# PSUM bank choice for the key/value low-rank norm factor inside the first gate GEMM of the gated MLA block

A Trainium2 kernel in Tile, reviewed for correctness before it was run.

## The reference

~~~python
import jax, jax.numpy as jnp
from jax import lax
import numpy as np
D_MODEL = 2048
BATCH = 1
SEQ = 512
DEPTH = 1
N_HEADS = 16
QK_NOPE_DIM = 128
QK_ROPE_DIM = 64
QK_HEAD_DIM = QK_NOPE_DIM + QK_ROPE_DIM
V_HEAD_DIM = 128
Q_LORA_RANK = 512
KV_LORA_RANK = 512
ROPE_THETA = 10000.0
Q_BLOCK = 128
POOL_WINDOWS = (2, 4, 8, 16)
POOL_GROUPS = 4
POOL_GROUP_DIM = D_MODEL // 8
POOL_WIDTH = POOL_GROUPS * POOL_GROUP_DIM
N_BRANCHES = 2
D_FF = (8 * D_MODEL + 3 * 256 - 1) // (3 * 256) * 256
EPS = 1e-6
IN_SPLITS = (Q_LORA_RANK, KV_LORA_RANK, QK_ROPE_DIM, POOL_WIDTH, N_BRANCHES * D_MODEL)
D_IN = sum(IN_SPLITS)
kernel_name = "hybrid_pool_mla_gated_block"
def rmsnorm(x, g):
    x32 = x.astype(jnp.float32)
    inv = lax.rsqrt(jnp.mean(x32 * x32, axis=-1, keepdims=True) + EPS)
    return (x32 * inv).astype(x.dtype) * g
def apply_rope(t, positions):
    half = QK_ROPE_DIM // 2
    inv_freq = ROPE_THETA ** (-jnp.arange(half, dtype=jnp.float32) / half)
    ang = positions.astype(jnp.float32)[..., None] * inv_freq
    cos = jnp.cos(ang)[:, :, None, :]
    sin = jnp.sin(ang)[:, :, None, :]
    t32 = t.astype(jnp.float32)
    t1, t2 = t32[..., :half], t32[..., half:]
    out = jnp.concatenate([t1 * cos - t2 * sin, t2 * cos + t1 * sin], axis=-1)
    return out.astype(t.dtype)
def causal_multiscale_pool(u):
    B, S, _ = u.shape
    ug = u.reshape(B, S, POOL_GROUPS, POOL_GROUP_DIM)
    cs = jnp.cumsum(ug.astype(jnp.float32), axis=1)
    cs = jnp.pad(cs, ((0, 0), (1, 0), (0, 0), (0, 0)))
    t = jnp.arange(S)
    outs = []
    for g, w in enumerate(POOL_WINDOWS):
        cs_g = cs[:, :, g]
        lo = jnp.maximum(t + 1 - w, 0)
        window_sum = cs_g[:, t + 1] - cs_g[:, lo]
        count = (t + 1 - lo).astype(jnp.float32)
        outs.append(window_sum / count[None, :, None] - ug[:, :, g].astype(jnp.float32))
    return jnp.stack(outs, axis=2).astype(u.dtype)
def causal_block_attention(q, k, v):
    B, S, H, Dq = q.shape
    nb = S // Q_BLOCK
    qb = q.reshape(B, nb, Q_BLOCK, H, Dq).transpose(1, 0, 2, 3, 4)
    kpos = jnp.arange(S)
    scale = QK_HEAD_DIM ** -0.5
    def one_block(args):
        i, qi = args
        s = jnp.einsum('bqhd,bkhd->bhqk', qi, k, preferred_element_type=jnp.float32) * scale
        qpos = i * Q_BLOCK + jnp.arange(Q_BLOCK)
        mask = kpos[None, :] <= qpos[:, None]
        s = jnp.where(mask[None, None], s, -jnp.inf)
        p = jax.nn.softmax(s, axis=-1).astype(v.dtype)
        return jnp.einsum('bhqk,bkhd->bqhd', p, v)
    out = lax.map(one_block, (jnp.arange(nb), qb))
    return out.transpose(1, 0, 2, 3, 4).reshape(B, S, H, v.shape[-1])
def setup_inputs(seed: int = 0) -> dict:
    key = jax.random.key(seed)
    ks = jax.random.split(key, 24)
    def w(k, shape, fan_in):
        return jax.random.normal(k, shape, jnp.float32) * fan_in ** -0.5
    def gain(k, shape):
        return 1.0 + 0.02 * jax.random.normal(k, shape, jnp.float32)
    L = DEPTH
    return {
        "x": jax.random.normal(ks[0], (BATCH, SEQ, D_MODEL), jnp.float32),
        "positions": jnp.broadcast_to(jnp.arange(SEQ, dtype=jnp.int32), (BATCH, SEQ)),
        "attn_norm_g": gain(ks[1], (L, D_MODEL)),
        "w_in": w(ks[2], (L, D_MODEL, D_IN), D_MODEL),
        "b_gate": 0.02 * jax.random.normal(ks[3], (L, N_BRANCHES * D_MODEL), jnp.float32),
        "q_a_norm_g": gain(ks[4], (L, Q_LORA_RANK)),
        "w_q_b": w(ks[5], (L, Q_LORA_RANK, N_HEADS * QK_HEAD_DIM), Q_LORA_RANK),
        "kv_a_norm_g": gain(ks[6], (L, KV_LORA_RANK)),
        "w_kv_b": w(ks[7], (L, KV_LORA_RANK, N_HEADS * (QK_NOPE_DIM + V_HEAD_DIM)), KV_LORA_RANK),
        "q_norm_g": gain(ks[8], (L, QK_HEAD_DIM)),
        "k_norm_g": gain(ks[9], (L, QK_HEAD_DIM)),
        "w_attn_o": w(ks[10], (L, N_HEADS * V_HEAD_DIM, D_MODEL), N_HEADS * V_HEAD_DIM),
        "w_pool_grp": w(ks[11], (L, POOL_GROUPS, POOL_GROUP_DIM, POOL_GROUP_DIM), POOL_GROUP_DIM),
        "pool_scale": gain(ks[12], (L, POOL_GROUPS, POOL_GROUP_DIM)),
        "w_pool_o": w(ks[13], (L, POOL_WIDTH, D_MODEL), POOL_WIDTH),
        "w_out": w(ks[14], (L, D_MODEL, D_MODEL), D_MODEL),
        "ffn_norm_g": gain(ks[15], (L, D_MODEL)),
        "w_ffn_gate": w(ks[16], (L, D_MODEL, D_FF), D_MODEL),
        "w_ffn_up": w(ks[17], (L, D_MODEL, D_FF), D_MODEL),
        "w_ffn_down": w(ks[18], (L, D_FF, D_MODEL), D_FF),
    }
def reference(x, positions, attn_norm_g, w_in, b_gate, q_a_norm_g, w_q_b, kv_a_norm_g, w_kv_b,
              q_norm_g, k_norm_g, w_attn_o, w_pool_grp, pool_scale, w_pool_o, w_out,
              ffn_norm_g, w_ffn_gate, w_ffn_up, w_ffn_down):
    B, S, _ = x.shape
    offsets = list(np.cumsum(IN_SPLITS)[:-1])
    for l in range(DEPTH):
        h = rmsnorm(x, attn_norm_g[l])
        proj = h @ w_in[l]
        c_q, c_kv, k_rope, u_pool, gate_logits = jnp.split(proj, offsets, axis=-1)
        gates = jax.nn.sigmoid(gate_logits + b_gate[l])
        g_pool, g_attn = gates[..., :D_MODEL], gates[..., D_MODEL:]
        pooled = causal_multiscale_pool(u_pool)
        pooled = jnp.einsum('bsgc,gcd->bsgd', pooled, w_pool_grp[l]) * pool_scale[l]
        y_pool = pooled.reshape(B, S, POOL_WIDTH) @ w_pool_o[l]
        q = (rmsnorm(c_q, q_a_norm_g[l]) @ w_q_b[l]).reshape(B, S, N_HEADS, QK_HEAD_DIM)
        kv = (rmsnorm(c_kv, kv_a_norm_g[l]) @ w_kv_b[l]).reshape(B, S, N_HEADS, QK_NOPE_DIM + V_HEAD_DIM)
        k_nope, v = kv[..., :QK_NOPE_DIM], kv[..., QK_NOPE_DIM:]
        k_rope_h = jnp.broadcast_to(k_rope[:, :, None, :], (B, S, N_HEADS, QK_ROPE_DIM))
        k = jnp.concatenate([k_nope, k_rope_h], axis=-1)
        q = rmsnorm(q, q_norm_g[l])
        k = rmsnorm(k, k_norm_g[l])
        q = jnp.concatenate([q[..., :QK_NOPE_DIM], apply_rope(q[..., QK_NOPE_DIM:], positions)], axis=-1)
        k = jnp.concatenate([k[..., :QK_NOPE_DIM], apply_rope(k[..., QK_NOPE_DIM:], positions)], axis=-1)
        attn = causal_block_attention(q, k, v)
        y_attn = attn.reshape(B, S, N_HEADS * V_HEAD_DIM) @ w_attn_o[l]
        mixed = g_pool * y_pool + g_attn * y_attn
        x = x + mixed @ w_out[l]
        h2 = rmsnorm(x, ffn_norm_g[l])
        x = x + (jax.nn.silu(h2 @ w_ffn_gate[l]) * (h2 @ w_ffn_up[l])) @ w_ffn_down[l]
    return x
_drawn_inputs = setup_inputs
def setup_inputs(seed=0):
    import zlib
    import numpy as np
    out = dict(_drawn_inputs(seed))
    spreads = {}
    factors = {'attn_norm_g': 5.137,
     'b_gate': 8.0,
     'q_a_norm_g': 23.265,
     'kv_a_norm_g': 23.655,
     'q_norm_g': 21.419,
     'k_norm_g': 22.076,
     'pool_scale': 16.274,
     'ffn_norm_g': 14.948}
    for name, (base, spread) in spreads.items():
        noise = np.random.default_rng([zlib.crc32(name.encode()), seed]).standard_normal(out[name].shape)
        drawn = base * np.exp(spread * noise) if base else spread * noise
        out[name] = __import__('jax').numpy.asarray(drawn.astype(out[name].dtype))
    for name, factor in factors.items():
        out[name] = (out[name] * factor).astype(out[name].dtype)
    return out
~~~

## The kernel before

This version deadlocked:

~~~text
DeadlockException: Deadlock detected!
Tile wsp_1914 (needed by I-1915, InstTensorCopy from kernel.py::129) is waiting for a slot of tag 'wsp' (without tag= or offset=, a tile's tag is its name) of pool 'stage' (bufs=5); all of that tag's slots are held by wsp_1781, wsp_1800, wsp_1815, wsp_1858, wsp_1883.
Tile psd_1888 (needed by I-1889, InstMatmult from kernel.py::222) is waiting for a slot of tag 'd' of pool 'psum' (bufs=1); all of that tag's slots are held by psd_1870.
Tile raw_1937 (needed by I-1938, InstDMACopy from kernel.py::138) is waiting for a slot of tag 'raw' (without tag= or offset=, a tile's tag is its name) of pool 'stage' (bufs=3); all of that tag's slots are held by raw_1784, raw_1818, raw_1886.
Tile raw_2308 (needed by I-2309, InstDMACopy from kernel.py::339) is waiting for a slot of tag 's' of pool 'slots' (bufs=36); all of that tag's slots are held by T_1230, T_1300, T_1320, T_1338, T_1919, T_1942, T_1960, T_1963, T_2058, T_2079, T_2097, T_2100, T_2157, T_2175, T_2190, T_2193, hT_140, hT_148, hT_157, hT_167, hT_174, hT_200, hT_220, hT_245, hT_267, hT_292, hT_314, hT_339, hT_361, hT_384, hT_405, hT_428, raw_2243, raw_2245, raw_2248, s_90.
If the tiles on a line above must be live at the same time, raise bufs= for their tag or give some of them another tag.
  line 1257, in kernel: with tile.TileContext(nc) as tc:
~~~

Parts that the change does not touch are left out, as marked.

~~~python
import math
from contextlib import ExitStack
import concourse.bass as bass
import concourse.tile as tile
from concourse import mybir
from concourse._compat import with_exitstack
F32 = mybir.dt.float32
F32R = mybir.dt.float32r
I32 = mybir.dt.int32
AF = mybir.ActivationFunctionType
ALU = mybir.AluOpType
AX = mybir.AxisListType
S = 512
NT = S // 128
D = 2048
KT = D // 128
NH = 16
NPAIR = NH // 2
D_FF = 5632
FT = D_FF // 128
HT = FT // 2
EPS = 1e-6
QK = 192
NEG = -1.0e36
WINDOWS = (2, 4, 8, 16)
V_G1, V_GQA, V_GKVA, V_BG, V_PS, V_G2, V_GQ, V_GK = 0, 16, 20, 24, 56, 64, 80, 81
N_VEC = 82
RAW_BUFS, WSP_BUFS = 3, 5
WS_BUFS = 5
WARM = 8
FILLS = (2, 1, 2, 1, 2, 1, 1, 6)
# ... lines 32 to 94 left out
def hybrid_block(ctx, tc, xT, pos, wcq, wckv, wkr, wu, wgp0, wgp, wga, wga3, wgrp, wpo, wq, wkv, wao, wo,
# ... lines 96 to 99 left out
    const = ctx.enter_context(tc.tile_pool(name="const", bufs=1))
    slots = ctx.enter_context(tc.tile_pool(name="slots", bufs=36))
    dram = ctx.enter_context(tc.tile_pool(name="dram", bufs=1, space=bass.MemoryType.DRAM))
    psum = ctx.enter_context(tc.tile_pool(name="psum", bufs=2, space=bass.MemoryType.PSUM))
    phase = ExitStack()
    keep_ctx = ExitStack()
    keep = keep_ctx.enter_context(tc.tile_pool(name="keep", bufs=1))
    stage = phase.enter_context(tc.tile_pool(name="stage", bufs=1))
    work = phase.enter_context(tc.tile_pool(name="work", bufs=1))
    SETS = ("aacc", "bbcd")
    BANKS = {"a": 2, "b": 2, "c": 3, "d": 1}
    def slot(dt=F32, name="s"):
        return slots.tile([128, 2, 512], dt, name=name, tag="s")
    def ps(tag):
        return psum.tile([128, 512], F32, name="ps" + tag, tag=tag, bufs=BANKS[tag])
    def tmp(w=512):
        return work.tile([128, 528], F32, name="tmp", tag="tmp", bufs=6)[:, :w]
    def pair_tile():
        return work.tile([128, 256], F32, name="pt", tag="pt", bufs=2)
    def rope_tile():
        return work.tile([128, NT, 128], F32, name="rt", tag="rt", bufs=2)
    ntag = [0]
    def small(shape, bufs=1, tag=None):
# ... lines 123 to 125 left out
        return const.tile(shape, F32, name=tag, tag=tag, bufs=bufs)
# ... lines 127 to 134 left out
    def load_unit(u):
        u.raw = stage.tile([128, 1024], F32, name="raw", tag="raw", bufs=RAW_BUFS)
        r = u.raw[:, :u.n]
        nc.sync.dma_start(r, u.ap.rearrange("p a n -> p (a n)"))
    def split_piece(p):
        p.t = stage.tile([128, 2, 512], F32R, name="wsp", tag="wsp", bufs=WSP_BUFS)
# ... lines 141 to 205 left out
    posi = const.tile([128, NT], I32, name="posi")
# ... lines 207 to 247 left out
    HK = KT // 2
    LO, HI = slice(0, 256), slice(256, 512)
# ... lines 250 to 285 left out
    T = {}
# ... lines 287 to 309 left out
    ORDER, FIRST = (1, 5, 6, 2, 7, 3, 4), (1, 5, 2, 6, 7, 3, 4)
    LOADS = ("11", "s1", "12", "s3", "22")
    NEED = {1: 1, 5: 2, 6: 2, 2: 3, 7: 4, 3: 4, 4: 5}
    depth, nraw = [WS_BUFS], [0]
    def raw_tile():
        nraw[0] += 1
        if depth[0] < WS_BUFS and nraw[0] % 7 >= 4:
            return fast[0].tile([128, 1024], F32, name="raw", tag="raw", bufs=3)
# ... lines 318 to 328 left out
    class Macro:
# ... lines 330 to 365 left out
        def fold(self, o, bank):
            u = fast[0].tile([128, 256], F32, name="u", tag="u", bufs=2)
            act.copy(out=u, in_=bank[:, HI])
            dve.tensor_tensor(out=o, in0=bank[:, LO], in1=u, op=ALU.add)
        def post(self, i):
# ... lines 371 to 373 left out
            elif i == 5:
                self.p5 = fast[0].tile([128, 512], F32, name="p5", tag="p5", bufs=1)
# ... lines 376 to 379 left out
            elif i == 2:
                self.gu = fast[0].tile([128, 2, 512], F32, name="gu", tag="gu", bufs=2)
# ... lines 382 to 393 left out
    def wide(name):
        return fast[0].tile([128, 2, 512], F32, name=name, tag="w", bufs=1)
    def split_unit(src, early=False):
        if early:
            h, l = (slot(F32R, "ws0").rearrange("p a n -> p (a n)") for _ in range(2))
        else:
            r = fast[0].tile([128, 2, 1024], F32R, name="ws", tag="ws", bufs=depth[0])
# ... lines 401 to 451 left out
    class Plain:
# ... lines 453 to 470 left out
        def post(self, u):
            if u < self.nu - 1:
                return
            for a in range(2):
                o = fast[0].tile([128, 2, 512], F32, name="gu", tag="gu", bufs=2)
# ... lines 476 to 479 left out
    hT = []
    xacc, lrsq = slot(), slot()
    xacc = xacc[:, 0, :]
    xk = {}
# ... lines 484 to 497 left out
    LR_d = dram.tile([16, 128, 2, 512], F32, name="LR_d")
# ... lines 499 to 516 left out
    inv_bc = small([128, 512], tag="bc")
    s_q, s_kv = small([128, NT]), small([128, NT])
    def x_factor():
        run, post = token_sums(t4, xacc, "b")
# ... lines 521 to 526 left out
    bc_prepare, bc_run = token_bc(inv_bc, invx, "b")
    def low_rank_factor(s, ssq, tag):
        run, post = token_sums(s, ssq, tag)
        r = small([128, NT])
# ... lines 531 to 551 left out
    gemm([wcq[0, 0][:, 0:1], wcq[0, 0][:, 1:2]] + units_of(wcq, 0, 8)[1:], h_of, SETS[0],
         low_rank_post(cq, lrsq[:, 0, :], V_GQA), ahead=make_h,
         hooks={k: (lambda k=k: prog.item(lambda: square_sum(xacc, xk[k - 1], k == 1))) for k in range(1, KT - 1)})
    prog.item(lambda: [square_sum(xacc, xk[k], False) for k in (KT - 2, KT - 1)])
# ... lines 556 to 644 left out
    gemm(units_of(wu, 0, 8), h_of, SETS[0], pool_post(0), hooks={
        1: x_factor,
        3: lambda: low_rank_factor(s_q, lrsq[:, 0, :], "b"),
        5: lambda: prog.item(bc_prepare),
        7: lambda: prog.item(bc_run),
# ... lines 650 to 652 left out
    groups = {6: lambda: group_product(0, "bb"), 8: lambda: group_product(1, "bb"), 11: lambda: group_product(2, "bb"),
              14: lambda: group_product(3, "bb")}
    gemm(units_of(wckv, 0, 8), h_of, SETS[0], low_rank_post(ckv, lrsq[:, 1, :], V_GKVA), hooks=groups)
    G_d = [dram.tile([KT, 128, 512], F32, name=f"G{i}_d") for i in range(2)]
    P_d = dram.tile([KT, 128, 512], F32, name="P_d")
    A_d = dram.tile([KT, 128, 512], F32, name="A_d")
# ... lines 659 to 665 left out
    tabq, tabk_ = keep.tile([128, NT, 128], F32, name="tabq", tag="tabq", bufs=1), []
    posf = small([128, NT])
    kr = keep.tile([128, NT, 64], F32, name="kr", tag="kr", bufs=1)
# ... lines 669 to 765 left out
    def norm_terms():
# ... lines 767 to 769 left out
        for c in range(4):
            s = s_q if c < 2 else s_kv
            dve.tensor_tensor(out=nA[:, :, c], in0=s, in1=s, op=ALU.mult)
            dve.tensor_scalar(out=nA[:, :, c], in0=nA[:, :, c], scalar1=1.0 / QK, scalar2=None, op0=ALU.mult)
            if c < 2:
                dve.tensor_scalar(out=nC[:, :, c], in0=s, scalar1=1.0 / QK ** 0.5, scalar2=None, op0=ALU.mult)
                dve.memset(nB[:, :, c], EPS)
            else:
                dve.tensor_copy(nC[:, :, c], s)
                dve.tensor_scalar(out=nB[:, :, c], in0=kss, scalar1=1.0 / QK, scalar2=EPS, op0=ALU.mult, op1=ALU.add)
    class Pair:
        def __init__(self, p):
            self.p = p
            self.wq = [x for u in range(2) for x in Unit(wq[p, u], 768, 384).pieces]
            self.wk = Unit(wkv[p, 0], 1024, 512).pieces
            self.wv = Unit(wkv[p, 1], 1024, 512).pieces
            self.tq, self.tk = {}, {}
            self.st = {}
    def heads(ap):
        return ap.rearrange("p (n d) -> p n d", n=2)
    def norm_chain(P, rows, c0):
        ss, inv, scl = (x[:, rows, c0:c0 + 2] for x in (P.ss, P.inv, P.scl))
        pool.tensor_tensor(out=ss, in0=ss, in1=nA[:, rows, c0:c0 + 2], op=ALU.mult)
        pool.tensor_tensor(out=ss, in0=ss, in1=nB[:, rows, c0:c0 + 2], op=ALU.add)
        n = rows.stop - rows.start
        pool.tensor_tensor(out=inv, in0=ss, in1=mhalf[:, 0:2 * n].rearrange("p (t n) -> p t n", n=2), op=ALU.pow)
        pool.tensor_tensor(out=scl, in0=inv, in1=nC[:, rows, c0:c0 + 2], op=ALU.mult)
    def q_item(P, t):
        tok = slice(t * 128, (t + 1) * 128)
        box = []
        def run():
            box.append(ps("a"))
            for k in range(4):
                mm3(box[0][:, 0:384], cq[k][:, 0, tok], cq[k][:, 1, tok], P.wq[k].h(slice(0, 384)),
                    P.wq[k].l(slice(0, 384)), k == 0, k == 3)
        def post():
            if t == 0:
                P.ss, P.inv, P.scl = (small([128, NT, 4], bufs=2, tag=n) for n in ("ss", "inv", "scl"))
            b3 = heads(box[0][:, 0:384])
            P.tq[t] = pair_tile()
            if t == 0:
                P.qr = rope_tile()
            dve.tensor_copy(heads(P.tq[t]), b3[:, :, 0:128])
            for h in range(2):
                act.activation(out=junk[0][:, 0:192], in_=b3[:, h, :], func=AF.Square, accum_out=P.ss[:, t, h:h + 1])
            rope(heads(P.qr[:, t, :]), b3[:, :, 128:192], tabq[:, t, :], 2)
            if t == NT - 1:
                norm_chain(P, slice(0, NT), 0)
        prog.item(run, P.wq, [(0, post)])
    def tr_item(P, t, src, c):
        tok = slice(t * 128, (t + 1) * 128)
        box = []
        def run():
            box.append(ps("c"))
            for j in range(2):
                pe.transpose(box[0][:, j * 128:(j + 1) * 128], src[t][:, j * 128:(j + 1) * 128], ident)
        def post():
            if t == 0 and c == 0:
                P.Nh, P.Nl = [slot(F32R, "Qh"), None], [slot(F32R, "Ql"), None]
            elif t == 0:
                P.Nh[1], P.Nl[1] = slot(F32R, "Kh"), slot(F32R, "Kl")
            split(P.Nh[c][:, :, tok], P.Nl[c][:, :, tok], heads(box[0][:, 0:256]), vcol(V_GQ + c))
        prog.item(run, (), [(0, post)])
    def rope_item(P, c):
        box = []
        def run():
            box.append(ps("c"))
            src = P.kr if c else P.qr
            for t in range(NT):
                pe.transpose(box[0][:, t * 128:(t + 1) * 128], src[:, t, :], ident)
        def post():
            b = box[0]
            lo, hi = slice(0, 64), slice(64, 128)
            r = slot(F32R, "R")
            act.copy(out=r[lo, 0, :], in_=b[lo])
            act.copy(out=r[hi, 1, :], in_=b[hi])
            if c == 0:
                P.QR = r
                dve.tensor_tensor(out=r[hi, 0, :], in0=b[lo], in1=r[lo, 0, :].bitcast(F32), op=ALU.subtract)
                dve.tensor_tensor(out=r[lo, 1, :], in0=b[hi], in1=r[hi, 1, :].bitcast(F32), op=ALU.subtract)
            else:
                P.KR = r
                P.KL = work.tile([128, 512], F32R, name="kl", tag="kl", bufs=2)
                dve.tensor_tensor(out=P.KL[lo], in0=b[lo], in1=r[lo, 0, :].bitcast(F32), op=ALU.subtract)
                dve.tensor_tensor(out=P.KL[hi], in0=b[hi], in1=r[hi, 1, :].bitcast(F32), op=ALU.subtract)
                act.copy(out=r[hi, 0, :], in_=b[lo])
                act.copy(out=r[lo, 1, :], in_=b[hi])
        prog.item(run, (), [(0, post)])
    def k_item(P, t):
        tok = slice(t * 128, (t + 1) * 128)
        box = []
        def run():
            box.append(ps("a"))
            for k in range(4):
                w, c = P.wk[k // 2], slice(k % 2 * 256, (k % 2 + 1) * 256)
                mm3(box[0][:, 0:256], ckv[k][:, 0, tok], ckv[k][:, 1, tok], w.h(c), w.l(c), k == 0, k == 3)
        def post():
            for h in range(2):
                act.activation(out=junk[0][:, 0:128], in_=box[0][:, h * 128:(h + 1) * 128], func=AF.Square,
                               accum_out=P.ss[:, t, 2 + h:3 + h])
            norm_chain(P, slice(t, t + 1), 2)
        def post1():
            if t == 0:
                P.kr = rope_tile()
            P.tk[t] = pair_tile()
            for h in range(2):
                act.activation(out=P.tk[t][:, h * 128:(h + 1) * 128], in_=box[0][:, h * 128:(h + 1) * 128],
                               func=AF.Copy, scale=P.scl[:, t, 2 + h:3 + h])
                pool.tensor_scalar(out=P.kr[:, t, h * 64:(h + 1) * 64], in0=kr[:, t, :],
                                   scalar1=P.inv[:, t, 2 + h:3 + h], scalar2=None, op0=ALU.mult)
        prog.item(run, P.wk, [(0, post), (2, post1)])
    def v_item(P, t):
        tok = slice(t * 128, (t + 1) * 128)
        box = []
        def run():
            box.append(ps("a"))
            for k in range(4):
                w, c = P.wv[k // 2], slice(k % 2 * 256, (k % 2 + 1) * 256)
                mm3(box[0][:, 0:256], ckv[k][:, 0, tok], ckv[k][:, 1, tok], w.h(c), w.l(c), k == 0, k == 3)
        def post():
            if t == 0:
                P.vh, P.vl = (slot(F32R, n).rearrange("p a (b d) -> p (a b) d", d=256) for n in ("Vh", "Vl"))
            split(P.vh[:, t, :], P.vl[:, t, :], box[0][:, 0:256], s_kv[:, t:t + 1])
        prog.item(run, P.wv, [(0, post)])
    def s_item(P, h, i):
        w = (i + 1) * 128
        q = slice(i * 128, (i + 1) * 128)
        hp = slice(h * 64, (h + 1) * 64)
        box = []
        def run():
            s = ps("b")
            box.append(s)
            mm3(s[:, :w], P.Nh[0][:, h, q], P.Nl[0][:, h, q], P.Nh[1][:, h, :w], P.Nl[1][:, h, :w], True, False)
            pe.matmul(s[:, :w], P.QR[:, h, q], P.KR[:, h, :w], start=False, stop=False)
            pe.matmul(s[:, :w], P.QR[hp, h, q], P.KL[hp, :w], start=False, stop=True)
        def post():
            s = box[0]
            st = small([128, 4], bufs=6, tag="st")
            box.append(st)
            dve.tensor_tensor(out=s[:, q], in0=s[:, q], in1=mask, op=ALU.add)
            dve.tensor_reduce(out=st[:, 0:1], in_=s[:, :w], axis=AX.X, op=ALU.max)
            dve.tensor_scalar(out=st[:, 1:2], in0=st[:, 0:1], scalar1=P.scl[:, i, h:h + 1], scalar2=-1.0,
                              op0=ALU.mult, op1=ALU.mult)
        def post1():
            s, st = box
            pe_ = tmp(w)
            act.activation(out=pe_, in_=s[:, :w], func=AF.Exp, scale=P.scl[:, i, h:h + 1], bias=st[:, 1:2],
                           accum_out=st[:, 2:3])
            P.st[h, i] = pe_
        def post2():
            st, pe_ = box[1], P.st[h, i]
            dve.reciprocal(out=st[:, 3:4], in_=st[:, 2:3])
            dve.tensor_scalar(out=pe_, in0=pe_, scalar1=st[:, 3:4], scalar2=None, op0=ALU.mult)
        prog.item(run, (), [(0, post), (1, post1), (2, post2)])
    def tp_item(P, h, i):
        q = slice(i * 128, (i + 1) * 128)
        box = []
        def run():
            box.append(ps("c"))
            for j in range(i + 1):
                pe.transpose(box[0][:, j * 128:(j + 1) * 128], P.st[h, i][:, j * 128:(j + 1) * 128], ident)
        def post():
            if i == 0:
                P.PT = [[slot(F32R, "PT") for _ in range(2)] for _ in range(2)]
            for jj in range(0, i + 1, 2):
                n = min(2, i + 1 - jj)
                split(P.PT[0][jj // 2][:, 0:n, q], P.PT[1][jj // 2][:, 0:n, q],
                      box[0][:, jj * 128:(jj + n) * 128].rearrange("p (n d) -> p n d", n=n))
        prog.item(run, (), [(0, post)])
    def pv_item(P, h):
        dc = slice(h * 128, (h + 1) * 128)
        box = []
        def run():
            box.append(ps("a"))
            for j in range(NT):
                c = slice(j * 128, 512)
                mm3(box[0][:, c], P.vh[:, j, dc], P.vl[:, j, dc], P.PT[0][j // 2][:, j % 2, c],
                    P.PT[1][j // 2][:, j % 2, c], j == 0, j == NT - 1)
        def post():
            o = tmp()
            act.copy(out=o, in_=box[0])
            nc.sync.dma_start(A_d[2 * P.p + h], o)
        prog.item(run, (), [(0, post)])
    def z_of(k):
        return zs[k]
    fill = []
    for m in range(KT):
        pg = []
        def fetch(m=m, pg=pg):
            pg.append(tmp())
            nc.sync.dma_start(pg[0], G_d[0][m])
        def post(acc, m=m, pg=pg):
            dve.tensor_tensor(out=pg[0], in0=acc, in1=pg[0], op=ALU.mult)
            nc.sync.dma_start(P_d[m], pg[0])
        fill += column([wpo[m]], z_of, "d", post, [(0, fetch)])
    plan = {k: [] for k in range(15)}
    for k, f in zip((0, 1, 2, 2, 3, 3, 4, 4), x_work(1)):
        plan[k].append(f)
    for k, f in zip((4, 6, 7, 7, 8, 8, 9, 9), x_work(2)):
        plan[k].append(f)
    for k, f in zip((9, 11, 12, 12, 13, 13, 14, 14), x_work(3)):
        plan[k].append(f)
    hooks = {k: (lambda fs=fs: prog.item(lambda: [f() for f in fs])) for k, fs in plan.items() if fs}
    def with_factor(f):
        def run():
            low_rank_factor(s_kv, lrsq[:, 1, :], "d")
            f()
        return run
    hooks[1] = with_factor(hooks[1])
    hooks[5] = lambda: prog.item(norm_terms)
    gemm(units_of(wgp0, 0, 8), h_of, SETS[1], gate_post(0, 0), hooks=hooks)
    prog.emit(load_unit, split_piece, start)
    phase.close()
    phase = ExitStack()
    depth[0] = 3
    fast[0] = phase.enter_context(tc.tile_pool(name="fastg", bufs=1, reuse_waits="tile"))
    E = mybir.EngineType
    phase.enter_context(tc.manual_schedule(engines={E.PE, E.Activation, E.DVE}))
    run = Run()
    for half, w, m0, n in ((0, wgp, 4, 12), (1, wga, 0, 12)):
        for m in range(0, n, 2):
            run.macro(Gates(half, w, m, m0))
    run.emit(2)
    phase.close()
    phase = ExitStack()
    stage = phase.enter_context(tc.tile_pool(name="stage1", bufs=1, reuse_waits="tile"))
    work = phase.enter_context(tc.tile_pool(name="work1", bufs=1, reuse_waits="tile"))
    depth[0] = WS_BUFS
    prog = Program()
    junk[:] = []
    P0 = Pair(0)
    head_items = []
    for t in range(4):
        head_items.append([lambda t=t: q_item(P0, t)])
        if t:
            head_items[-1].append(lambda t=t: tr_item(P0, t - 1, P0.tq, 0))
    head_items.append([lambda: tr_item(P0, 3, P0.tq, 0), lambda: k_item(P0, 0), lambda: rope_item(P0, 0)])
    for t in range(1, 4):
        head_items.append([lambda t=t: k_item(P0, t)])
    head_items.append([lambda: tr_item(P0, 0, P0.tk, 1), lambda: v_item(P0, 0)])
    for t in range(1, 4):
        head_items.append([lambda t=t: tr_item(P0, t, P0.tk, 1), lambda t=t: v_item(P0, t)])
    def run_all(fs):
        for f in fs:
            f()
    head_items[-1].append(lambda: rope_item(P0, 1))
    def restart(load_next):
        load_next()
        load_next()
        junk.append(tmp())
        for parts in (cq, ckv, zs):
            fetch_back(parts)
    gemm(units_of(wga3, 0, 8), h_of, SETS[0], gate_post(1, 3),
         hooks={3 + i: (lambda fs=fs: run_all(fs)) for i, fs in enumerate(head_items)})
    ROUND = ("V1 S00 S02 q0 S01 T00 q1 S03 rq0 rq1 q2 q3 S10 rq2 T02 T01 f k0 T03 rq3 S11 k1 "
             "S12 rk0 V0 rk1 k2 Rq S13 T10 T11 k3 v0 T12 f T13 v1 rk2 v2 Rk f rk3 f v3").split()
    nfill = [0]
    def fill_step():
        if nfill[0] < len(fill):
            fill[nfill[0]]()
            nfill[0] += 1
    cur, prev = P0, None
    for p in range(NPAIR):
        nxt = Pair(p + 1) if p + 1 < NPAIR else None
        left = 2 * FILLS[p]
        for tok in ROUND:
            if tok == "V1":
                if prev is not None:
                    pv_item(prev, 1)
            elif tok[0] == "S":
                s_item(cur, int(tok[1]), int(tok[2]))
            elif tok[0] == "T":
                tp_item(cur, int(tok[1]), int(tok[2]))
            elif tok == "V0":
                pv_item(cur, 0)
            elif tok[0] == "R":
                if nxt is not None:
                    rope_item(nxt, "qk".index(tok[1]))
            elif tok == "f" or nxt is None:
                if left and not tok.startswith("r"):
                    fill_step()
                    left -= 1
            elif tok[0] == "q":
                q_item(nxt, int(tok[1]))
            elif tok[0] == "k":
                k_item(nxt, int(tok[1]))
            elif tok[0] == "v":
                v_item(nxt, int(tok[1]))
            elif tok[1] == "q":
                tr_item(nxt, int(tok[2]), nxt.tq, 0)
            else:
                tr_item(nxt, int(tok[2]), nxt.tk, 1)
        prev, cur = cur, nxt
    while nfill[0] < len(fill):
        fill_step()
    pv_item(prev, 1)
    aT, a_raw = {}, {}
    def load_a(k):
        a_raw[k] = slot(F32, "ar")
        nc.sync.dma_start(a_raw[k], A_d[2 * k:2 * k + 2].rearrange("a p n -> p a n"))
    def make_a(k):
        if k % 2 == 0:
            for kk in range(0 if k == 0 else k // 2 + 3, min(k // 2 + 4, 8)):
                load_a(kk)
        s2 = slot(F32R, "aT")
        split(s2[:, 0, :], s2[:, 1, :], a_raw[k // 2][:, k % 2, :])
        aT[k] = s2
    mixT = {}
    for j in range(4):
        pgs = {}
        def fetch(j=j, pgs=pgs):
            for m in range(4):
                pgs[m] = slot(F32, "pg")
                nc.sync.dma_start(pgs[m][:, 0, :], P_d[4 * j + m])
                nc.sync.dma_start(pgs[m][:, 1, :], G_d[1][4 * j + m])
        def post(acc, m, j=j, pgs=pgs):
            pg = pgs[m]
            dve.tensor_tensor(out=pg[:, 1, :], in0=acc[m], in1=pg[:, 1, :], op=ALU.mult)
            dve.tensor_tensor(out=pg[:, 0, :], in0=pg[:, 0, :], in1=pg[:, 1, :], op=ALU.add)
            s2 = slot(F32R, "mixT")
            split(s2[:, 0, :], s2[:, 1, :], pg[:, 0, :])
            mixT[4 * j + m] = s2
        def pre(k, j=j, fetch=fetch):
            r = []
            if j == 0:
                r.append((3, lambda: make_a(k)))
            if k == 15:
                r.append((4, fetch))
            return r
        gemm(units_of(wao, j, 8), lambda k: aT[k], SETS[j % 2], post, pre=pre)
    X2_d = dram.tile([KT, 128, 512], F32, name="X2_d")
    F_d = dram.tile([FT, 128, 512], F32, name="F_d")
    xacc2 = [None]
    macros = [GateUp(f) for f in range(FT)]
    rest = []
    for j in range(4):
        x2 = {}
        tiles = (2 * j, 2 * j + 1, HK + 2 * j, HK + 2 * j + 1)
        def fetch(j=j, x2=x2):
            if j == 0:
                xacc2[0] = slot()[:, 0, :]
            for a, k0 in enumerate((2 * j, HK + 2 * j)):
                x2[a] = slot(F32, "x2")
                nc.sync.dma_start(x2[a], xT[k0:k0 + 2].rearrange("a p n -> p a n"))
        later = []
        def post(acc, m, j=j, x2=x2, tiles=tiles, later=later):
            xm, xs = x2[m // 2][:, m % 2, :], tmp()
            dve.tensor_tensor(out=xs, in0=acc[m], in1=xm, op=ALU.add)
            dve.tensor_scalar(out=xm, in0=xs, scalar1=vcol(V_G2 + tiles[m]), scalar2=None, op0=ALU.mult)
            pool.dma_start(X2_d[tiles[m]], xs)
            if j < 3:
                square_sum(xacc2[0], xs, j == 0 and m == 0)
                if m == 3:
                    later.extend(Operands("x", j, x2[0], x2[1], slot_temp).steps())
                return
            if m == 0:
                later.append(Operands("x", j, x2[0], x2[1], slot_temp))
            o = later[0]
            if m == 1:
                o.difference()
                o.part(1)
                o.part(5)
            if m == 3:
                o.part(2)
                o.sums()
                rest.extend(lambda i=i: o.part(i) for i in (6, 7, 3, 4))
            square_sum(xacc2[0], xs, False)
        def hook(steps, n):
            def run():
                for f in steps[:n]:
                    f()
                del steps[:n]
            return lambda: prog.item(run)
        hooks = {}
        if j:
            hooks = {k: hook(before, 2) for k in (range(2, 14, 2) if j < 3 else range(4, 9))}
        if j == 3:
            hooks[9] = lambda: prog.item(lambda: macros[0].load("11"))
            hooks[10] = lambda: prog.item(lambda: [macros[0].load("s1"), macros[0].prepare(1)])
            hooks[11] = lambda: prog.item(lambda: macros[0].prepare(5))
        before = later
        gemm(units_of(wo, j, 8), lambda k: mixT[k], SETS[j % 2], post, pre=[(0, fetch)], hooks=hooks, last=j == 3, tail=4 if j == 3 else None)
    inv2_bc = small([128, 512], tag="bc")
    inv2, t42 = small([128, NT]), small([128, NT])
    prog.emit(load_unit, split_piece, restart)
    phase.close()
    keep_ctx.close()
    phase = ExitStack()
    fast[0] = phase.enter_context(tc.tile_pool(name="fast", bufs=1, reuse_waits="tile"))
    phase.enter_context(tc.manual_schedule(engines={E.PE, E.Activation, E.DVE}))
    sums_run, sums_post = token_sums(t42, xacc2[0], "a")
    bc2_prepare, bc2_run = token_bc(inv2_bc, inv2, "a", lambda: fast[0].tile([128, 512], F32, name="dg", tag="gu", bufs=2))
    def operand_work(key, f0):
        os = [Operands(key, j, None, None, wide) for j in range(4)]
        def fetch(j):
            o = os[j]
            o.t, o.b = slot(F32, "t"), slot(F32, "b")
            for a in range(2):
                load_acts(o.t[:, a, :], f0 + 2 * j + a)
                load_acts(o.b[:, a, :], f0 + 8 + 2 * j + a)
        r = []
        for j, o in enumerate(os):
            w = o.steps()
            if j < 3:
                w.insert(5, lambda j=j: fetch(j + 1))
            r += w
# ... lines 1176 to 1203 left out
def kernel(x, positions, attn_norm_g, w_in, b_gate, q_a_norm_g, w_q_b, kv_a_norm_g, w_kv_b,
# ... lines 1205 to 1252 left out
    for name, a in ins.items():
        arrays["in_" + name] = a
        args.append(nc.dram_tensor("in_" + name, a.shape, mybir.dt.from_np(a.dtype), kind="ExternalInput").ap())
    out = nc.dram_tensor("out_0", (KT, 128, 512), F32, kind="ExternalOutput").ap()
# ... lines 1257 to 1262 left out
~~~

## The change

The key/value low-rank norm factor `s_kv` is computed by a small PE reduction slipped between the K steps of the first gate GEMM. That GEMM accumulates in the set `"bbcd"`, so the reduction takes its bank from tag `a`, which the preceding `wckv` GEMM has finished with. The PE can then run the reduction early in the GEMM, and `s_kv` is ready before `norm_terms` at hook 5.

~~~diff
--- before.py
+++ after.py
@@ -971,9 +971,9 @@
         plan[k].append(f)
     hooks = {k: (lambda fs=fs: prog.item(lambda: [f() for f in fs])) for k, fs in plan.items() if fs}
     def with_factor(f):
         def run():
-            low_rank_factor(s_kv, lrsq[:, 1, :], "d")
+            low_rank_factor(s_kv, lrsq[:, 1, :], "a")
             f()
         return run
     hooks[1] = with_factor(hooks[1])
     hooks[5] = lambda: prog.item(norm_terms)
~~~

## The check

The check is the build for the chip, then a run in the instruction-level simulator with its race detector on. The run must end, and the outputs must be finite and agree with the reference within bounds. The ways it can end:

A. it passes
B. a data race: two accesses to the same memory (SBUF, PSUM or DRAM) that nothing orders, a PSUM bank conflict among them
C. a semaphore race: a wait that different increments can meet, or an increment or clear that is not ordered with a wait and can change what the wait sees
D. deadlock or hang: instructions wait on each other for ever, whether the build finds the cycle, the simulator stops, or the run times out
E. NaN or inf turns up in an output or on the way
F. wrong values: finite, but they differ from the reference by more than the check allows
G. a read of memory that was never written or still holds another tile's data, or an access out of bounds
H. the build refuses the kernel: no space, an operand or instruction that the hardware rules do not allow, or a check of the builder such as low-precision accumulation
I. the chip stops the program with an error

## The review, before the run

**The edited place.** `SETS = ("aacc", "bbcd")` and `BANKS = {"a": 2, "b": 2, "c": 3, "d": 1}`. The four tags hold 2+2+3+1 = 8 tiles of `[128, 512]` F32. Per the Trainium skill's PSUM page, that is every bank of the core, so no spare bank exists.

The gate GEMM `gemm(units_of(wgp0, 0, 8), h_of, SETS[1], ...)` holds b, b, c and d from K step 0 to its post. The old code asked for a second `d` at hook 1. The report matches: `psd_1888` waits while `psd_1870` holds the only `d`.

With `"a"`, the last holders are the two accumulators of the `wckv` GEMM on `SETS[0]`. They are freed by `low_rank_post(ckv, lrsq[:, 1, :], ...)`, which the factor depends on anyway. This place is now sound.

**Other lines of the old report.**
- `wsp_1914` and `raw_1937` wait behind weight pieces whose matmuls never issued.
- `raw_2308` waits while 16 `T`, 16 `hT`, three `raw` and `s_90` fill 36 slots. `s_90` looks like `lrsq`, which is freed once the factor has read it.
- All three follow from the stuck PE and should clear.

**What the report says about PE order.** `wsp_1781` to `wsp_1883` are all numbered before the waiting matmul I-1889, so their splits did not depend on it. All sixteen `hT` tiles were present. The matmuls of the next gate steps had their operands, yet none ran and freed a `wsp`. The PE therefore did not pass the blocked item, and items issue in `prog` order. No line visible in the third phase relaxes this: it uses the same `Program` and `prog.emit`.

**Same test on the other hooked GEMMs.**
- `wu` on `SETS[0]` hooks `x_factor`, `low_rank_factor(s_q, ..., "b")` and `bc_run` on `b`. Safe.
- `wckv` on `SETS[0]` hooks `group_product(..., "bb")`. Safe.
- `wgp0` on `SETS[1]` now hooks `a`. The `x_work` steps appear to need no bank: the twelve `T` tiles numbered after I-1889 were made although that matmul never ran. Safe.
- `wga3`: `gemm(units_of(wga3, 0, 8), h_of, SETS[0], gate_post(1, 3), hooks={3 + i: ...})`. It holds a, a, c, c for K steps 0 to 15. `head_items` has 4+1+3+1+3 = 12 entries, so the hooks fall at 3 to 14, all inside the GEMM.
  - `tr_item` and `rope_item` take `ps("c")`. Three minus two leaves one, enough in sequence.
  - `q_item`, `k_item` and `v_item` take `ps("a")`. Two minus two leaves none.

At hook 3, `q_item(P0, 0)` runs `box.append(ps("a"))` and its first matmul needs a third `a`. An `a` is released only after `gate_post(1, 3)` reads the accumulators, and that needs the last K step. Those matmuls sit behind `q_item` in PE order. This is the same cycle as the old one, on tag `a`. `SETS[1]` would leave two `a` and two `c` free for these items.

**Attention rounds.** Scores use `b`, transposes `c`, projections and PV `a`, and fills `d`. No GEMM is open there. `2 * sum(FILLS)` is 32, and the `while nfill[0] < len(fill)` loop drains any remainder.

**Data order.** `lrsq[:, 1, :]` is written by the `wckv` post and read at hook 1. The numbering leaves room for the last post before gate step 0, but `gemm` is hidden, so this is not fully closed. `norm_terms` at hook 5 reads `s_kv` after hook 1. `hooks[5]` overwrites nothing, because `plan[5]` is empty, and `hooks[1]` exists because `plan[1]` is filled.

**Numerics.** The edit changes only the bank. Formulas, shapes and dtypes stay the same.

**Least trust.** The `wga3` GEMM with the pair-0 items on tag `a`. The only escape is the scheduler moving later K steps ahead of `q_item`, and the old report argues against that.

Chances: A 17%, B 2%, C 1%, D 72%, E 1%, F 3%, G 2%, H 2%, I 0%.

Forecast: D

## The result

The version deadlocked.

~~~text
DeadlockException: Deadlock detected!
Tile psa_4431 (needed by I-4432, InstMatmult from kernel.py::149) is waiting for a slot of tag 'a' of pool 'psum' (bufs=2); all of that tag's slots are held by psa_4380, psa_4381.
Tile wsp_4468 (needed by I-4469, InstTensorCopy from kernel.py::129) is waiting for a slot of tag 'wsp' (without tag= or offset=, a tile's tag is its name) of pool 'stage1' (bufs=5); all of that tag's slots are held by wsp_4372, wsp_4375, wsp_4396, wsp_4411, wsp_4426.
Tile raw_4514 (needed by I-4515, InstDMACopy from kernel.py::138) is waiting for a slot of tag 'raw' (without tag= or offset=, a tile's tag is its name) of pool 'stage1' (bufs=3); all of that tag's slots are held by raw_4370, raw_4378, raw_4429.
If the tiles on a line above must be live at the same time, raise bufs= for their tag or give some of them another tag.
  line 1257, in kernel: with tile.TileContext(nc) as tc:
~~~

## The repair

A later version passed the same check. Against the failing version:

~~~diff
--- before.py
+++ after.py
@@ -1013,19 +1013,19 @@
         for f in fs:
             f()
     head_items[-1].append(lambda: rope_item(P0, 1))
     def restart(load_next):
         load_next()
         load_next()
         junk.append(tmp())
         for parts in (cq, ckv, zs):
             fetch_back(parts)
-    gemm(units_of(wga3, 0, 8), h_of, SETS[0], gate_post(1, 3),
+    gemm(units_of(wga3, 0, 8), h_of, SETS[1], gate_post(1, 3),
          hooks={3 + i: (lambda fs=fs: run_all(fs)) for i, fs in enumerate(head_items)})
     ROUND = ("V1 S00 S02 q0 S01 T00 q1 S03 rq0 rq1 q2 q3 S10 rq2 T02 T01 f k0 T03 rq3 S11 k1 "
              "S12 rk0 V0 rk1 k2 Rq S13 T10 T11 k3 v0 T12 f T13 v1 rk2 v2 Rk f rk3 f v3").split()
     nfill = [0]
     def fill_step():
         if nfill[0] < len(fill):
             fill[nfill[0]]()
             nfill[0] += 1
     cur, prev = P0, None
~~~

## Why

**The fault.** The failing line is `gemm(units_of(wga3, 0, 8), h_of, SETS[0], gate_post(1, 3),`, which the change under review left as it was. `SETS[0]` is `"aacc"`, so this GEMM keeps two `a` and two `c` banks from its first K step until `gate_post` has read them. `BANKS` gives tag `a` two slots, so none is left.

The `hooks=` argument puts twelve entries of `head_items` at K steps 3 to 14. The first is `q_item(P0, 0)`, whose `run` does `box.append(ps("a"))` and starts with an `mm3` into that bank. `k_item` and `v_item` take tag `a` as well.

**Order in the code.** The holders `psa_4380` and `psa_4381` come first. They have adjacent numbers, as two accumulators made together would. The waiter `psa_4431`, needed by matmul I-4432, comes later.

The gaps fit hook 3. `wsp_4396`, `wsp_4411` and `wsp_4426` stand 15 apart. That is one `wsp` tile, two split instructions, and twelve matmuls (four accumulators, three per `mm3`). Numbers 4384 to 4395 leave room for the twelve matmuls of one more step, so three K steps precede the waiter. The bodies of `mm3`, `split_piece` and `gemm` are left out, so this is a fit and not a proof.

**Who waits for whom.** The matmul on `psa_4431` waits for `psa_4380` or `psa_4381` to be released. Those wait for `gate_post`, which needs K step 15. The remaining K steps come after `q_item` in code order.

Letting the PE take them early would not help either, if pieces are split in item order. `P0.wq` is four pieces (two units of 768 columns in pieces of 384). None is released before the `q_item`s run, so four of the five `wsp` slots are tied up. The fifth can serve GEMM pieces only until hook 7, where `k_item(P0, 0)` brings the two pieces of `P0.wk`. The first would take that slot and wait behind tag `a` too, so step 7's piece would get no slot.

`wsp_4468` and `raw_4514` are later in code order than the waiter. All their holders are earlier than it, so these two lines fit the same jam seen from the weight stream.

**What the change did.** Moving the factor from `"d"` to `"a"` in the `wgp0` GEMM removed the earlier cycle. The new report has no line for tag `d` or pool `slots`. Its staging pool is `stage1`, which is opened two phases later. The `wga3` line was already wrong in the older version; scheduling had stopped before it.

**The repair.** One line changes: `SETS[0]` becomes `SETS[1]`, or `"bbcd"`. The GEMM then holds two `b`, one `c` and one `d`. Two `a` are free for `q_item`, `k_item` and `v_item`, and two `c` for `tr_item` and `rope_item`. None of the hooks uses `b` or `d`. The score items on `b` and the fill columns on `d`, which `fill_step` calls, come after the GEMM.

This breaks the cycle itself; no check is relaxed. The version passed with the earlier `"a"` still in `low_rank_factor`. No run shown here tests the repair without that earlier edit.

**Not settled.** The evidence does not say which pieces the five held `wsp` tiles are, or why `raw_4370` was still held. It also does not show how far the scheduler could have reordered the PE's work.

## On a chip

Nothing reaches the chip, because the build stops with `DeadlockException` while it assigns slots. If the same waits were emitted in code order, the PE would hang: the Trainium skill's PSUM page says matmuls start and complete in program order, so the later K steps could not pass the blocked `q_item`. That second statement is inference, not run.

## The review in hindsight

The review forecast D and named the cause. The deciding step was repeating the bank count on other hooked GEMMs, `wga3` among them, not only on the edited one: "`q_item`, `k_item` and `v_item` take `ps("a")`. Two minus two leaves none." It also named `SETS[1]` as the choice that leaves two `a` and two `c`, which is the repair. Its judgement that the edited place was now sound agrees with the new report, where the tag `d` line is gone.

One gap remained: "The only escape is the scheduler moving later K steps ahead of `q_item`, and the old report argues against that." This leaned on observed behaviour. A count of `WSP_BUFS = 5` against four `P0.wq` pieces and the first `P0.wk` piece at hook 7 would have narrowed that escape, on the assumption that pieces are split in item order.

## What to carry to other kernels

When a deadlock over a PSUM tag is cured in one place, repeat the same count at every other place where work is slipped into an open accumulation. Where the engine issues its work in code order, subtract the banks the accumulation holds from the tag's `bufs`, and require, for each tag the inserted items take, at least as many left as those items hold at once. A deadlock report shows where scheduling stopped, so the same mistake in a later phase can stay unseen until the first is gone.
